# A change to a kernel

A Trainium2 kernel in raw Bass. Each change is traced through the code before it is run; then its result is given, and at the end why.

## The inputs

From the reference program:

~~~python
D_MODEL = 1024
BATCH = 1
SEQ = 512
DEPTH = 1
DEC_BATCH = 1
DEC_SEQ = 32
PAST_LEN = 128
CHUNK = 64
WINDOW = 128
WIN_CHUNKS = WINDOW // CHUNK
BAND = (WIN_CHUNKS + 1) * CHUNK
D_MIX = D_MODEL
HEAD_DIM = 64
N_HEADS = 8
N_KV_HEADS = 2
GQA_GROUP = N_HEADS // N_KV_HEADS
D_ATTN = N_HEADS * HEAD_DIM
D_KV = N_KV_HEADS * HEAD_DIM
D_CONV = D_MIX - D_ATTN
CONV_WIDTH = 3
D_FF = 2816
D_PLE = 256
RMS_EPS = 1e-6
ATTN_SCALE = HEAD_DIM ** -0.5
Q_END = D_ATTN
K_END = Q_END + D_KV
V_END = K_END + D_KV
B_END = V_END + D_CONV
C_END = B_END + D_CONV
D_IN = C_END + D_CONV
kernel_name = 'hymba_swa_sink_shortconv_macaron_ple_step'
_drawn_inputs = setup_inputs
def setup_inputs(seed: int = 0) -> dict:
    key = jax.random.key(seed)
    ks = iter(jax.random.split(key, 40))
    nrm = lambda shape, scale=1.0: jax.random.normal(next(ks), shape, jnp.float32) * scale
    gain = lambda dim: 1.0 + nrm((DEPTH, dim), 0.01)
    return {
        'x_prompt': nrm((BATCH, SEQ, D_MODEL)),
        'x_sample': nrm((DEC_BATCH, DEC_SEQ, D_MODEL)),
        'cache_attn_k': nrm((DEPTH, DEC_BATCH, WINDOW, N_KV_HEADS, HEAD_DIM)),
        'cache_attn_v': nrm((DEPTH, DEC_BATCH, WINDOW, N_KV_HEADS, HEAD_DIM)),
        'cache_conv': nrm((DEPTH, DEC_BATCH, CONV_WIDTH - 1, D_CONV)),
        'p_prompt': nrm((DEPTH, BATCH, SEQ, D_PLE)),
        'p_sample': nrm((DEPTH, DEC_BATCH, DEC_SEQ, D_PLE)),
        'norm_ffn1_pre': gain(D_MODEL),
        'w_ffn1_gate_up': nrm((DEPTH, D_MODEL, 2 * D_FF), D_MODEL ** -0.5),
        'w_ffn1_down': nrm((DEPTH, D_FF, D_MODEL), D_FF ** -0.5),
        'norm_ffn1_post': gain(D_MODEL),
        'norm_mix_pre': gain(D_MODEL),
        'w_in': nrm((DEPTH, D_MODEL, D_IN), D_MODEL ** -0.5),
        'conv_w': nrm((DEPTH, CONV_WIDTH, D_CONV), CONV_WIDTH ** -0.5),
        'attn_sinks': nrm((DEPTH, N_HEADS), 0.5),
        'norm_attn_out': gain(D_ATTN),
        'norm_conv_out': gain(D_CONV),
        'w_out': nrm((DEPTH, D_MIX, D_MODEL), D_MIX ** -0.5),
        'norm_mix_post': gain(D_MODEL),
        'norm_ffn2_pre': gain(D_MODEL),
        'w_ffn2_gate_up': nrm((DEPTH, D_MODEL, 2 * D_FF), D_MODEL ** -0.5),
        'w_ffn2_down': nrm((DEPTH, D_FF, D_MODEL), D_FF ** -0.5),
        'norm_ffn2_post': gain(D_MODEL),
        'norm_ple_pre': gain(D_MODEL),
        'w_ple_gate': nrm((DEPTH, D_MODEL, D_MODEL), D_MODEL ** -0.5),
        'w_ple_proj': nrm((DEPTH, D_PLE, D_MODEL), D_PLE ** -0.5),
        'norm_ple_post': gain(D_MODEL),
    }
def setup_inputs(seed=0):
    import zlib
    import numpy as np
    out = dict(_drawn_inputs(seed))
    spreads = {}
    factors = {'norm_ffn1_pre': 5.996,
     'norm_ffn1_post': 8.0,
     'norm_mix_pre': 3.765,
     'attn_sinks': 64.0,
     'norm_attn_out': 198.06,
     'norm_conv_out': 198.196,
     'norm_mix_post': 46.658,
     'norm_ffn2_pre': 197.291,
     'norm_ffn2_post': 200.0,
     'norm_ple_pre': 171.639,
     'norm_ple_post': 200.0,
     'cache_conv': 4.669}
    for name, (base, spread) in spreads.items():
        noise = np.random.default_rng([zlib.crc32(name.encode()), seed]).standard_normal(out[name].shape)
        drawn = base * np.exp(spread * noise) if base else spread * noise
        out[name] = __import__('jax').numpy.asarray(drawn.astype(out[name].dtype))
    for name, factor in factors.items():
        out[name] = (out[name] * factor).astype(out[name].dtype)
    return out
~~~

## The kernel

This version passes the check below. Parts that the changes do not touch are left out, as marked.

~~~python
from contextlib import ExitStack
import concourse.bass as bass
from concourse import mybir
F32 = mybir.dt.float32
F32R = mybir.dt.float32r
ALU = mybir.AluOpType
ACT = mybir.ActivationFunctionType
AX_X = mybir.AxisListType.X
P = 128
SLOTS = 4
MAXK = 11
A, B = 0, 1
def encoder_layer(nc, t):
    SEQ, D = t["x_prompt"].shape[1:]
    DEC = t["x_sample"].shape[1]
    T = SEQ + DEC
    HT = T // 2
    KD = D // P
    FF = t["w_ffn1_down"].shape[1]
    KF = FF // P
# ... lines 21 to 24 left out
    CHUNK, DH = 64, 64
    SCALE = DH ** -0.5
    EPS = 1e-6
    NCH = SEQ // CHUNK
    TB = SEQ - HT
    XT = SEQ // P + 1
# ... lines 31 to 52 left out
    before = [max([b for b in range(c) if slot_of[b] == slot_of[c]], default=None) for c in range(NCHUNK)]
# ... lines 54 to 67 left out
    BLOCK = {1: (0, 0), 2: (0, 1), 7: (1, 2), 5: (1, 3), 6: (2, 4), 3: (2, 5), 4: (3, 6)}
# ... lines 69 to 91 left out
    TASKS = [(c, p) for p in range(2) for c in range(NCH)] + [("sample", 0)]
    NTASK = len(TASKS)
    MIX_ATTN0 = 10
    ctx = ExitStack()
    with ctx:
        def sb(name, shape, dt=F32):
            return ctx.enter_context(nc.sbuf_tensor(name, shape, dt))
        def sem(name):
            return ctx.enter_context(nc.semaphore(name))
# ... lines 101 to 106 left out
        r = sb("r", [P, KD, T])
# ... lines 108 to 112 left out
        ident = sb("ident", [P, P])
# ... lines 114 to 117 left out
        TILE = T * 4
# ... lines 119 to 121 left out
        LOWER = X_HI_B + 2 * TILE
        UPPER = LOWER + KF * TILE
        X_HI_A = UPPER + KF * TILE
# ... lines 125 to 128 left out
        y_down = at(X_LO, ("y_down", [P, KD, T], F32))
        x_lo = at(X_LO, ("x_lo", [P, KD, T], F32R))
        x_hi_b = at(X_HI_B, ("x_hi_b", [P, 2, T], F32R))
        x_hi_a = at(X_HI_A, ("x_hi_a", [P, KD - 2, T], F32R))
        h_raw = at(LOWER, ("h_raw", [P, KF, T], F32))
        h_lo = at(LOWER, ("h_lo", [P, KF, T], F32R))
        h_hi = at(UPPER, ("h_hi", [P, KF, T], F32R))
        x_hi_up, x_lo_up = at(LOWER + 6 * TILE, ("x_hi_up", [P, KD, T], F32R), ("x_lo_up", [P, KD, T], F32R))
        w_early = [at(LOWER + 2 * TILE, ("w_early0", [P, 2, KD, P], F32R)),
                   at(UPPER + 8 * TILE, ("w_early1", [P, 2, KD, P], F32R)),
                   at(UPPER + 12 * TILE, ("w_early2", [P, 2, KD, P], F32R))]
        raw_up, s31 = at(RAW, ("raw_up", [P, SLOTS, KD, P], F32), ("s31", [P, 2, BLK], F32))
        x12 = at(RAW + SLOTS * KD * P * 4, ("x12", [P, 4, HT], F32))
        w_up, s24_first = at(WEIGHTS, ("w_up", [P, 3, 2, KD, P], F32R), ("s24_first", [P, 2, BLK], F32))
        odd_blocks, even_blocks, kept, s24_rest = at(
            WEIGHTS, ("odd_blocks", [P, 2, 7, BLK], F32R), ("even_blocks", [P, 2, 7, BLK], F32R),
            ("kept", [P, 4, HT], F32), ("s24_rest", [P, 2, BLK], F32))
        w_up3 = at(WEIGHTS + 2 * JOB, ("w_up3", [P, 2, KD, P], F32R))
        t_hi, t_raw = at(UPPER, ("t_hi", [P, 7, 4, HT], F32R), ("t_raw", [P, 7, 4, HT], F32))
        t_lo = at(UPPER + 4 * 7 * HT * 4, ("t_lo", [P, 7, 4, HT], F32R))
        x_tok, g_rows = at(UPPER, ("x_tok", [P, XT, D], F32), ("g_rows", [nrows, P], F32))
        zq, cv, cinp, ac, zk, rs, den = at(
# ... lines 151 to 159 stand in the diff
             ("conv_rows", [P, 2, 2, KA], F32), ("conv_new", [4 * KA, P], F32),
             ("rmix", [P, 2, HT], F32), ("ssm", [P, 4, HT], F32),
             ("sinks", [P, 8], F32), ("sink", [P, 3, 2], F32), ("nsink", [P, 3, 2], F32),
             ("mx", [P, 2, 2], F32), ("nm", [P, 2, 2], F32), ("se", [P, 2, 2], F32), ("es", [P, 2, 2], F32))
        y_out = at(UPPER + 20 * TILE, ("y_out", [P, KD, T], F32))
        LATE = HT % P
        pT_hi, pT_lo, y_ple, p_tok, out_tok, y_gain, rms_tok, rstd_tok, late = at(
            LOWER, ("pT_hi", [P, 2 * KP, T], F32R), ("pT_lo", [P, 2 * KP, T], F32R), ("y_ple", [P, KD, T], F32),
            ("p_tok", [P, XT, T], F32), ("out_tok", [P, XT, D], F32), ("y_gain", [P, KD, T], F32),
            ("rms_tok", [P, XT + 1], F32), ("rstd_tok", [P, XT], F32), ("late", [P, 2, LATE + HT], F32))
        bank = ctx.enter_context(nc.psum_tensor("bank", [P, 4, 512], F32))
        misc = ctx.enter_context(nc.psum_tensor("misc", [P, 4, 512], F32))
        bO, bS, bT = misc[:, 2, :], misc[:, 2, :], misc[:, 3, :]
        scores_at = misc[:, 0:2, 0:3 * CHUNK]
        p_rest = misc[:, 1, 0:KP * DEC]
# ... lines 175 to 190 left out
        def job_blocks(j, part, first, last):
            return (odd_blocks if j % 2 else even_blocks)[:, part, first:last, :]
# ... lines 193 to 211 left out
        w_loaded = [sem(f"w_loaded{s}") for s in range(SLOTS)]
        hi_made, lo_made, half_used = sem("hi_made"), sem("lo_made"), sem("half_used")
        unit_done = sem("unit_done")
        x_in = [sem(f"x_in{i}") for i in range(XT)]
        g_first_in, g_in, cache_in, sink_in, p_in = sem("g_first_in"), sem("g_in"), sem("cache_in"), sem("sink_in"), sem("p_in")
        consts, turned_g, g_made = sem("consts"), sem("turned_g"), sem("g_made")
        x_hi_first = sem("x_hi_first")
        x_turned, r_loaded, r_loaded_act = sem("x_turned"), sem("r_loaded"), sem("r_loaded_act")
        y_scaled, r_ready, x_hi_made, x_ready = sem("y_scaled"), sem("r_ready"), sem("x_hi_made"), sem("x_ready")
        first_squared, squared, summed, sum_done = sem("first_squared"), sem("squared"), sem("summed"), sem("sum_done")
        rooted, inverted = sem("rooted"), sem("inverted")
        g_scaled, gate_act, u_scaled = sem("g_scaled"), sem("gate_act"), sem("u_scaled")
        h_made = sem("h_made")
        x_scaled, t_made = [sem("x_scaled1"), sem("x_scaled2")], [sem("t_made1"), sem("t_made2")]
        t_hi_made, t_lo_made = [sem("t_hi_made1"), sem("t_hi_made2")], [sem("t_lo_made1"), sem("t_lo_made2")]
        s31_made, s24_made = [sem("s31_made1"), sem("s31_made2")], [sem("s24_made1"), sem("s24_made2")]
        block_hi_made = [sem("block_hi_made1"), sem("block_hi_made2")]
        block_lo_made = [sem("block_lo_made1"), sem("block_lo_made2")]
        product_done = [sem("product_done1"), sem("product_done2")]
        p1_kept, u2_kept, u4_kept = ([sem(f"{n}{i}") for i in (1, 2)] for n in ("p1_kept", "u2_kept", "u4_kept"))
        gate_a_made, gate_a_act, gate_b_act = ([sem(f"{n}{i}") for i in (1, 2)]
                                               for n in ("gate_a_made", "gate_a_act", "gate_b_act"))
        up_b_made, up_a_made, h_job_made = ([sem(f"{n}{i}") for i in (1, 2)]
                                            for n in ("up_b_made", "up_a_made", "h_job_made"))
        h_hi_made, h_lo_made = ([sem(f"{n}{i}") for i in (1, 2)] for n in ("h_hi_made", "h_lo_made"))
# ... lines 237 to 242 stand in the diff
        turned_p, probs_turned, pv_done, attn_ready = sem("turned_p"), sem("probs_turned"), sem("pv_done"), sem("attn_ready")
        m_scaled, m_hi_made, m_ready = sem("m_scaled"), sem("m_hi_made"), sem("m_ready")
        p_turned, p_hi_made, p_ready = sem("p_turned"), sem("p_hi_made"), sem("p_ready")
        y_gained, r_turned, r_tok_made = sem("y_gained"), sem("r_turned"), sem("r_tok_made")
        late_padded, late_squared = sem("late_padded"), sem("late_squared")
        y_turned_sample, sample_scaled, sample_made = sem("y_turned_sample"), sem("sample_scaled"), sem("sample_made")
        y_turned, tok_rooted, tok_inverted, out_made = sem("y_turned"), sem("tok_rooted"), sem("tok_inverted"), sem("out_made")
        stored, state_stored, state_moved = sem("stored"), sem("state_stored"), sem("state_moved")
        MIX_UNITS = [(m, h) for g in range(0, len(MIX), 4) for h in (A, B)
                     for m in (("c3", "x3", "c2", "x2") if (g, h) == (12, B) else MIX[g:g + 4])]
        TASKS_A = NCH + (HT - 1) // CHUNK + 1
        OUT_SQUARES = [(kind, h, k) for kind, n in (("y", KD // 2), ("r", KD)) for h in (A, B) for k in range(n)]
        MIX_SQUARES = [(0, k) for k in range(KA)] + [(n, k) for n in (1, 3) for k in (0, 1)] + \
                      [(2, k) for k in range(KA)] + [(n, k) for n in (1, 3) for k in (2, 3)]
# ... lines 257 to 271 stand in the diff
                for s, w in (("down1", "w_ffn1_down"), ("down2", "w_ffn2_down"))}
        w_in = t["w_in"][0].rearrange("(k p) n -> p k n", p=P)
        w_out, w_gate, w_proj = t["w_out"][0], t["w_ple_gate"][0], t["w_ple_proj"][0]
        def chunk_loads(c):
            s, j, slot = stage_of[c], c - C0[stage_of[c]], raw[:, slot_of[c]]
            cols = slice(j * P, j * P + P)
            if s == "mix":
                kind = MIX[j]
                if kind[0] == "q":
                    n = int(kind[1])
                    return [(slot[:, 0:KD, e * DH:(e + 1) * DH],
                             w_in[:, :, e * DA // 2 + n * DH:e * DA // 2 + (n + 1) * DH]) for e in range(2)]
                at = {"k": DA, "v": DA + P}.get(kind)
                if at is None:
                    at = VE + "bcx".index(kind[0]) * DA + int(kind[1]) * P
                return [(slot[:, 0:KD, :], w_in[:, :, at:at + P])]
            if s == "out":
                return [(slot[e * DH:(e + 1) * DH, 0:KA, :],
                         w_out[e * DA // 2:(e + 1) * DA // 2, cols].rearrange("(k p) n -> p k n", p=DH))
# ... lines 291 to 314 left out
        def p_parts(dst, n):
# ... lines 316 to 319 left out
            return [(dst[:, 2 * k, 0:HT], misc[:, 2 + k, 0:HT]), (dst[:, 2 * k + 1, 0:TB], misc[:, 2 + k, HT:SEQ])]
# ... lines 321 to 339 left out
        SHARED = 4
        def own_square_at(k):
            return (tU, sq)[(k - SHARED) // 2][:, k % 2, :]
        def sums_asked(n):
            return n + 1 - sum(own < n for own in OWN_SUMS)
# ... lines 345 to 348 left out
        def _(sp):
# ... lines 350 to 359 left out
            def load_up(s, first, last):
                for c in range(C0[s] + first, C0[s] + last):
# ... lines 362 to 378 left out
            def load_gains():
                rows = "a (k p) -> (a k) p"
                for name in ("norm_ffn1_post", "norm_mix_pre", "norm_mix_post", "norm_ffn2_pre", "norm_ffn2_post",
                             "norm_ple_pre", "norm_ple_post"):
                    sp.dma_start(g_rows[COL[name]:COL[name] + KD, :], t[name].rearrange(rows, p=P)).then_inc(g_in, 16)
                for name, n, src in (("norm_conv_out", KA, t["norm_conv_out"].rearrange(rows, p=P)),
# ... lines 385 to 388 left out
                for e in range(2):
                    sp.dma_start(g_rows[at:at + KA, e * DH:(e + 1) * DH],
                                 t["norm_attn_out"][0, e * DA // 2:(e + 1) * DA // 2].rearrange("(k p) -> k p", p=DH))\
# ... lines 392 to 400 left out
            for s, d in (("up1", "down1"), ("up2", "down2")):
# ... lines 402 to 408 left out
                if s == "up1":
                    mix, flat, rows = C0["mix"], "a b w g d -> (a b w) (g d)", "a b j (k p) -> (a b j k) p"
                    load_short(range(mix, mix + SLOTS))
                    sp.wait_ge(unit_done, U0["mix"])
                    for name, dst in (("k", k_cache), ("v", v_cache)):
# ... lines 414 to 416 left out
                    sp.wait_ge(band_ready, 3)
                    for name, prompt, sample in (("k", k_new[:], k_own[:]), ("v", v_band[:, NCH - 2, :], v_own[:])):
                        sp.dma_start(t[f"new_{name}_prompt"].rearrange(flat), prompt).then_inc(state_stored, 16)
                        sp.dma_start(t[f"new_{name}_sample"].rearrange(flat)[WINDOW - DEC:WINDOW, :], sample)\
# ... lines 421 to 423 left out
                    for name, at in (("prompt", 0), ("sample", 2 * KA)):
                        sp.dma_start(t[f"new_conv_{name}"].rearrange(rows, p=P), conv_new[at:at + 2 * KA, :])\
# ... lines 426 to 432 left out
            for tt in (0, 1, 2, XT - 1, 3):
                dst = t["y_prompt"][0, tt * P:(tt + 1) * P, :] if tt < XT - 1 else t["y_sample"][0]
                for part in range(2):
                    cols = slice(part * D // 2, (part + 1) * D // 2)
# ... lines 437 to 444 left out
        def _(pool):
            nc.gpsimd.memset(ones[:], 1.0).then_inc(consts, 1)
            nc.gpsimd.memset(eps[:], EPS).then_inc(consts, 1)
            nc.gpsimd.memset(ident[:], 0.0).then_inc(consts, 1)
            pool.wait_ge(consts, 3)
            nc.gpsimd.affine_select(out=ident[:], in_=ident[:], compare_op=ALU.not_equal, fill=1.0, base=0,
                                    pattern=[[-1, P]], channel_multiplier=1).then_inc(consts, 1)
            def add(s, dst, first, i=0, per=0):
# ... lines 453 to 456 left out
                if first:
# ... lines 458 to 477 left out
                    run(s, h, per_half, False)
                    run(s + per_half, h, SHARED if h == B and own_sum else KD, True)
                    s += per_half + KD
            def weight_sums(n, s):
                for j in range(NJ):
                    pool.wait_ge(s31_made[n], j + 1)
                    if j > 1:
                        pool.wait_ge(block_lo_made[n], 4 * (j - 1) + 3)
                    a = job_raw(s, j)
                    nc.gpsimd.tensor_tensor(s24(j)[:, 0, :], s31[:, 1, :], a[:, 0, :], ALU.add).then_inc(s24_made[n], 1)
                    pool.wait_ge(s24_made[n], 2 * j + 1)
                    nc.gpsimd.tensor_tensor(s24(j)[:, 1, :], s24(j)[:, 0, :], a[:, 1, :], ALU.add).then_inc(s24_made[n], 1)
            run(SQ0["start"], A, KD, True)
            run(SQ0["start"] + KD, B, KD, True)
            weight_sums(0, "up1")
# ... lines 493 to 498 stand in the diff
            for j, (n, k) in enumerate(MIX_SQUARES):
                add(SQ0["mix"] + j, ssm[:, n, :], k == 0)
            for h in (A, B):
                run(SQ0["out"] + 4 * h, h, 4, True)
            for j, (kind, h, k) in enumerate(OUT_SQUARES):
                if (kind, h) == ("r", A):
                    continue
                add(SQ0["out"] + 8 + j, ssq[:, h, :], kind == "r" and k == 0)
            weight_sums(1, "up2")
            last_group(groups(SQ0["down2"], 2, DOWN_GROUPS), 2, True)
            nc.gpsimd.memset(late[:, :, 0:LATE], 0.0).then_inc(late_padded, 1)
            for g in range(2):
                for h in (A, B):
                    run(SQ0["ple"] + 8 * g + 4 * h, h, 2 if (g, h) == (1, B) else 4, g == 0)
            pool.wait_ge(r_tok_made, XT)
# ... lines 514 to 518 left out
        def _(act):
            def split_hi(c, i=0):
# ... lines 521 to 533 left out
                nc.scalar.activation(chunk_part(c, 0), chunk_raw(c), ACT.Copy).then_inc(hi_made, 1)
# ... lines 535 to 545 left out
            def high(ci, k, h):
                nc.scalar.activation(x_high(ci, k, h), half(r, k, h), ACT.Copy, scale=gain(CHAIN[ci][1], k))\
# ... lines 548 to 563 left out
            def token_hi(n, b):
                act.wait_ge(*((x_scaled[n], 2), (x_scaled[n], 1), (t_made[n], 3), (t_made[n], 2), (t_made[n], 1),
                              (x_scaled[n], 4), (t_made[n], 4))[b])
                nc.scalar.activation(t_hi[:, b], t_raw[:, b], ACT.Copy).then_inc(t_hi_made[n], 1)
            def block_hi(n, s, j, m):
# ... lines 569 to 579 left out
                nc.scalar.activation(job_blocks(j, 0, *SPLITS[m]), split_source(s, j, m), ACT.Copy)\
                    .then_inc(block_hi_made[n], 1)
            def keep_p1(n, j):
# ... lines 583 to 585 left out
                nc.scalar.activation(p1_kept_at, chain_bank(j), ACT.Copy).then_inc(p1_kept[n], 1)
            def keep_u2(n, j):
# ... lines 588 to 590 left out
                nc.scalar.activation(u2_kept_at(j), chain_bank(j), ACT.Copy).then_inc(u2_kept[n], 1)
            def keep_u4(n, j):
# ... lines 593 to 595 left out
                nc.scalar.activation(u4_kept_at, chain_bank(j), ACT.Copy).then_inc(u4_kept[n], 1)
# ... lines 597 to 639 left out
            def hidden_hi(n, h, g):
# ... lines 641 to 648 left out
                nc.scalar.activation(h_hi[:, a:b, h * HT:(h + 1) * HT], h_raw[:, a:b, h * HT:(h + 1) * HT], ACT.Copy)\
                    .then_inc(h_hi_made[n], 1)
            def evacuate(u, y_tile, s, i=0):
                act.wait_ge(unit_done, i * 4 + (u + 1))
                square(psum(u), s, i, 4).then_inc(squared, 1)
                nc.scalar.activation(y_tile, psum(u), ACT.Copy).then_inc(y_ready, 1)
# ... lines 655 to 663 left out
            def p_hi(n):
                act.wait_ge(p_turned, n + 1)
                for dst, src in p_parts(pT_hi, n):
                    i = nc.scalar.activation(dst, src, ACT.Copy)
# ... lines 668 to 736 left out
            def load_r(i):
                act.wait_ge(x_turned, i + 1)
                nc.scalar.activation(r[:, 0:4, i * P:(i + 1) * P],
                                     turned_at[i][:, 0].rearrange("p (k c) -> p k c", k=4), ACT.Copy)\
                    .then_inc(r_loaded_act, 1)
            def first_squares(first, last):
                for k in range(first, last):
# ... lines 744 to 755 left out
            first_squares(4, KD)
            load_r(3)
            act.wait_ge(r_loaded_act, 4)
            act.wait_ge(r_loaded, 5)
            up_stage(0, "up1", "down1", 0, KD, 1)
            down_stage("down1", 1)
            def mix_first():
                chain(1, B, SQ0["mix"] - KD)
                root(SUM0["down1"] + 3, D)
            def softmax_exp(d):
                b, n = d % 2, task_keys(d)
                act.wait_ge(neg_max, d + 1)
                for g in range(2):
                    nc.scalar.activation(probs[:, b, g, 0:n], scores_at[:, g, 0:n], ACT.Exp,
                                         bias=nm[:, b, g:g + 1], scale=SCALE, accum_out=rs[:, b, g:g + 1])
                act.wait_ge(sink_arg, d + 1)
# ... lines 772 to 782 stand in the diff
                    n, k = MIX_SQUARES[j]
                    h, kind = divmod(n, 2)
                    if kind:
                        act.wait_ge(z_ready, MIX_UNITS.index((f"b{k}", h)) + 1)
                    else:
                        act.wait_ge(attn_ready, TASKS_A if h == A else NTASK)
                    square(half(ac, kind * KA + k, h), SQ0["mix"] + j).then_inc(squared, 1)
            def mix_his(n):
                h, kind = divmod(n, 2)
                for k in range(KA):
                    act.wait_ge(m_scaled, n * KA + k + 1)
                    nc.scalar.activation(half(m_hi, kind * KA + k, h), half(ac, kind * KA + k, h), ACT.Copy,
                                         scale=gain("norm_conv_out" if kind else "norm_attn_out", k))\
                        .then_inc(m_hi_made, 1)
            def mix_root(n):
                root(SUM0["mix"] + n, DA)
            c0 = C0["mix"]
            mix_first()
# ... lines 801 to 810 stand in the diff
            nc.scalar.activation(v_own[:], bS[0:DEC, 2 * P:3 * P], ACT.Copy)
            nc.scalar.activation(k_own[:], bS[0:DEC, 3 * P:4 * P], ACT.Copy).then_inc(band_ready, 1)
            for v in range(MIX_ATTN0, len(MIX_UNITS)):
                d = v - MIX_ATTN0
                if 1 <= d <= NTASK:
                    copy_probs(d - 1)
                if d < NTASK:
                    softmax_exp(d)
                if v % 8 >= 4 and v < 32:
                    split_hi(c0 + SLOTS + 4 * (v // 8) + v % 4)
                if v == 25:
                    mix_squares(0, KA)
                if v == 27:
                    mix_squares(KA, 2 * KA)
                if v == 29:
                    mix_squares(2 * KA, 3 * KA)
# ... lines 827 to 840 left out
            nc.scalar.activation(conv_new[:], bT[0:4 * KA, 0:P], ACT.Copy).then_inc(conv_out, 1)
# ... lines 842 to 852 left out
            def highs(first, last):
                for k in range(first, last):
# ... lines 855 to 882 left out
            def ple_square(g):
# ... lines 884 to 889 left out
                for m in range(2):
# ... lines 891 to 894 left out
                    nc.scalar.activation(half(y_gain, 2 * i + m, h), y, ACT.Copy, scale=gain("norm_ple_post", 2 * i + m))\
                        .then_inc(y_gained, 1)
            def copy_r(tt):
                n = token_tile(tt)
                act.wait_ge(r_turned, tt + 1)
                nc.scalar.activation(out_tok[0:n, tt, :].rearrange("p (b c) -> p b c", b=2), misc[0:n, 2:4, :], ACT.Copy)\
# ... lines 901 to 934 left out
            for part in range(2):
                nc.scalar.activation(sample_y(part), out_banks(XT - 1)[0:DEC, part, :], ACT.Copy,
# ... lines 937 to 939 left out
        def _(dve):
# ... lines 941 to 1145 left out
            def p_lo(n):
                dve.wait_ge(p_hi_made, n + 1)
                for (dst, src), (hi, _) in zip(p_parts(pT_lo, n), p_parts(pT_hi, n)):
# ... lines 1149 to 1176 left out
            def rest_of_gains():
                rest = slice(KD, nrows)
# ... lines 1179 to 1205 left out
            nc.vector.tensor_copy(r[:, :, SEQ:T], misc[:, 2, 0:KD * DEC].rearrange("p (k n) -> p k n", k=KD))\
# ... lines 1207 to 1211 left out
            def evacuate(v):
# ... lines 1213 to 1216 left out
                if kind == "v":
                    nc.vector.tensor_tensor(zv[:, h * HT:(h + 1) * HT], ps, scale, ALU.mult).then_inc(z_ready, 1)
                    return
                if kind == "q":
                    q_prompt = zq[:, 0:KA * SEQ].rearrange("p (c k n) -> p k c n", k=KA, n=CHUNK)[:, j]
                    q_sample = zq[:, KA * SEQ:KA * T].rearrange("p (k n) -> p k n", k=KA)[:, j]
                    whole, rest = divmod(HT, CHUNK)
                    if h == A:
                        pieces = [(0, whole * CHUNK, q_prompt[:, 0:whole, :]),
                                  (whole * CHUNK, HT, q_prompt[:, whole, 0:rest])]
                    else:
                        pieces = [(0, CHUNK - rest, q_prompt[:, whole, rest:CHUNK]),
                                  (CHUNK - rest, TB, q_prompt[:, whole + 1:NCH, :]), (TB, HT, q_sample)]
                    for a, b, dst in pieces:
                        src, by = ps[:, a:b], scale[:, a:b]
                        if len(dst.shape) == 3:
                            src, by = (z.rearrange("p (c n) -> p c n", n=CHUNK) for z in (src, by))
# ... lines 1234 to 1246 left out
                for n, (a, b) in enumerate(ranges):
                    token = h * HT + a
                    pad = 2 if token < SEQ else 4
                    if kind == "k":
                        at = token if token < SEQ else SEQ + WINDOW
# ... lines 1252 to 1262 left out
                if kind == "x":
# ... lines 1264 to 1266 left out
                    a, n = (0, HT) if h == A else (HT, T + 2 - HT)
# ... lines 1268 to 1278 left out
            def softmax_max(d):
                b, n, p = d % 2, task_keys(d), 2 if TASKS[d][0] == "sample" else TASKS[d][1]
# ... lines 1281 to 1288 left out
            def softmax_scale(d):
# ... lines 1290 to 1295 left out
                for g in range(2):
                    i = nc.vector.tensor_scalar(probs[:, b, g, 0:n], probs[:, b, g, 0:n], den[:, b, g:g + 1], None,
                                                ALU.mult)
                i.then_inc(probs_ready, 1)
            def attention_out(d):
                c, p = TASKS[d]
                dve.wait_ge(pv_done, d + 1)
                if c == "sample":
                    dst = ac[:, 0:KA, SEQ:T]
                else:
                    dst = ac[:, 2 * p:2 * p + 2, c * CHUNK:(c + 1) * CHUNK]
                nc.vector.tensor_copy(dst, bO[:, 0:P].rearrange("p (t n) -> p t n", n=dst.shape[2]))\
                    .then_inc(attn_ready, 1)
            def mix_scale(n):
                h, kind = divmod(n, 2)
                invert(SUM0["mix"] + n, rmix[:, kind, :])
                for k in range(KA):
                    src = half(ac, kind * KA + k, h)
                    nc.vector.tensor_tensor(src, src, rmix[:, kind, :], ALU.mult).then_inc(m_scaled, 1)
            def mix_los(n):
                h, kind = divmod(n, 2)
                name = "norm_conv_out" if kind else "norm_attn_out"
                for k in range(KA):
                    dve.wait_ge(m_hi_made, n * KA + k + 1)
                    nc.vector.scalar_tensor_tensor(half(m_lo, kind * KA + k, h), half(ac, kind * KA + k, h), gain(name, k),
                                                   half(m_hi, kind * KA + k, h).bitcast(F32), ALU.mult, ALU.subtract)\
                        .then_inc(m_ready, 1)
            def sinks_by_row():
                dve.wait_ge(sink_in, 16)
                for e in range(2):
                    rows = slice(e * DH, (e + 1) * DH)
                    nc.vector.tensor_copy(sink[rows, 0:2, :],
                                          sinks[rows, :].rearrange("r (g p e) -> r e p g", g=2, p=2)[:, e])\
                        .then_inc(sinks_made, 1)
                for q in range(4):
                    rows = slice(q * DEC, (q + 1) * DEC)
                    nc.vector.tensor_copy(sink[rows, 2, :], sinks[rows, q:8:4]).then_inc(sinks_made, 1)
# ... lines 1333 to 1341 left out
            for v in range(4, len(MIX_UNITS)):
# ... lines 1343 to 1352 left out
                if v == 32:
                    for s, at in enumerate((SEQ, T + 2)):
                        i = nc.vector.tensor_copy(conv_rows[:, s], cinp[:, :, at:at + 2].rearrange("p k r -> p r k"))
# ... lines 1356 to 1389 left out
            def token_inverse(k):
# ... lines 1391 to 1393 left out
                cols = slice(whole[0], whole[-1] + 1)
# ... lines 1395 to 1428 left out
        def _(pe):
            def product(u, tiles, hooks=None, marks=None):
                n = len(tiles)
                for k, (c, kk, hi, lo) in enumerate(tiles):
# ... lines 1433 to 1437 left out
                    mm = nc.tensor.matmul(psum(u), wl, hi, start=False, stop=(k == n - 1))
                    if marks and k in marks:
                        mm.then_inc(marks[k], 1)
                mm.then_inc(unit_done, 1)
            def all_sums(n, size=None):
# ... lines 1443 to 1453 left out
                src = ssm[:, k, :] if 0 <= k < 4 else ssq[:, SUM_HALF[n], :]
                nc.tensor.matmul(sum_bank(n), ones[:], src, start=True, stop=True).then_inc(sum_done, 1)
            def add_square(n, k):
                s = SUMMED[n] - KD + k
                first = SHARED if n == SUM0["down2"] + 3 else 0
                if k == first and first:
# ... lines 1460 to 1464 left out
                nc.tensor.matmul(sum_bank(n), ones[:], own_square_at(k) if first else sq[:, s % 2, :],
# ... lines 1466 to 1477 left out
            def lo_pass(u, c, low, h, wait=None):
                for k in range(KD):
                    if wait:
                        wait(k)
                    mm = nc.tensor.matmul(psum(u), chunk_part(c, 0)[:, k, :], low(k, h),
                                          start=False, stop=(k == KD - 1))
                mm.then_inc(unit_done, 1)
            def first_units(units, ci, h, hooks_hi={}, hooks_lo={}, second={}, lead=KD, between=lambda: None):
# ... lines 1486 to 1493 left out
                for n, (u, c, _) in enumerate(units):
# ... lines 1495 to 1513 left out
            def seven(n, s):
                for j, p in SEVEN:
                    split, place = BLOCK[p]
# ... lines 1517 to 1534 left out
                    hi, lo = (job_blocks(j, part, place, place + 1).rearrange("p b (k c) -> p (b k) c", k=4)
# ... lines 1536 to 1538 left out
                    for k in range(4):
# ... lines 1540 to 1543 left out
                        mm = nc.tensor.matmul(out, lo[:, k, :], x_h, start=False, stop=(k == 3), skip_group_check=True)
                    mm.then_inc(product_done[n], 1)
            def up_stage(n, s, ci, hooks_hi, second, n_pre, after_b=lambda: None):
                for h in (A, B):
                    units = [(U0[s] + 2 * p + m, C0[s] + 2 * PAIRS[p][0] + m, lambda p=p, m=m: up_ready(s, p, m))
                             for p in (2 * h, 2 * h + 1) for m in range(2)]
                    if h == A and ci:
                        def high(k, h):
                            return x_high(ci, k, h)
                        def adds(first, last, at):
                            return {at + k - first: lambda k=k: add_square(OWN_SUMS[0], k) for k in range(first, last)}
# ... lines 1555 to 1557 left out
                        for m, (u, c, _) in enumerate(units):
                            lo_pass(u, c, lambda k, h: x_low(ci, k, h), A,
                                    None if m else lambda k: pe.wait_ge(x_ready, 16 * ci + k + 1))
                    elif h == A:
# ... lines 1562 to 1567 left out
                        for m, (u, c, _) in enumerate(units):
# ... lines 1569 to 1580 left out
            def down_group(s, i, n, hooks_b={}):
                for h in (A, B):
                    for m in range(2):
                        u, c = U0[s] + 2 * h + m, C0[s] + 2 * m
                        hooks = hooks_b.get(m) if h == B else None
                        first, order = isinstance(i, int) and i == 0 and h == A and m == 0, list(range(KF))
                        if h == A:
                            pe.wait_ge(lo_made, i * 4 + split_no[c if first else c + 1])
                        if isinstance(i, int) and i == 0:
# ... lines 1590 to 1593 left out
                            if m == 0:
                                order = [k for g in H_ORDER for k in range(*H_GROUPS[g])]
                                hooks = {order.index(a): (lambda v: lambda: pe.wait_ge(h_lo_made[n], v))(
                                             len(H_GROUPS) * h + g + 1) for g, (a, _) in enumerate(H_GROUPS)}
                            if first:
# ... lines 1599 to 1612 left out
            def turn(dst, src, n=P):
                return nc.tensor.transpose(dst, src, ident[0:n, 0:n])
            pe.wait_ge(consts, 4)
            pe.wait_ge(g_first_in, 16)
            turn(bank[:, 0, 0:KD], g_rows[0:KD, :], KD).then_inc(turned_g, 1)
            def turn_x(i):
# ... lines 1619 to 1622 left out
                for k in range(KD):
                    tr = turn(turned_at[i][:, k // 4, k % 4 * P:(k % 4 + 1) * P], x_tok[:, i, k * P:(k + 1) * P])
                tr.then_inc(x_turned, 1)
            def turn_x_sample():
# ... lines 1627 to 1629 left out
                for k in range(KD):
                    tr = turn(misc[:, 2, k * DEC:(k + 1) * DEC], x_tok[0:DEC, XT - 1, k * P:(k + 1) * P], DEC)
                tr.then_inc(x_turned, 1)
# ... lines 1633 to 1638 left out
            def turn_gains():
                pe.wait_ge(g_in, 16 * 12)
                turn(misc[:, 2, 0:nrows], g_rows[:], nrows).then_inc(turned_g, 1)
# ... lines 1642 to 1644 left out
            def scores(d):
                c, p = TASKS[d]
                if d:
                    pe.wait_ge(exp_made, d)
                else:
                    pe.wait_ge(inverted, SUM0["mix"])
                for g in range(2):
                    rows = slice(g * DH, (g + 1) * DH)
                    if c == "sample":
                        q, keys = zq[rows, KA * SEQ:KA * T], zk[rows, SEQ:SEQ + WINDOW + DEC]
                    else:
                        q = zq[rows, (2 * c + p) * P:(2 * c + p + 1) * P]
                        keys = zk[rows, max(c - 2, 0) * CHUNK:(c + 1) * CHUNK]
                    mm = nc.tensor.matmul(scores_at[:, g, 0:task_keys(d)], q, keys, start=True, stop=True)
                mm.then_inc(scored, 1)
            def turn_probs(d):
# ... lines 1661 to 1681 stand in the diff
                    pe.wait_ge(z_ready, 8)
                    for m in range(4):
                        tr = turn(bS[:, m * P:(m + 1) * P], zv[:, m * CHUNK:m * CHUNK + P])
# ... lines 1685 to 1691 stand in the diff
                    turn(bS[:, 0:P], k_cache[:])
                    turn(bS[:, P:2 * P], zk[:, SEQ - WINDOW:SEQ])
                    turn(bS[0:DEC, 2 * P:3 * P], zv[:, SEQ:T])
                    turn(bS[0:DEC, 3 * P:4 * P], zk[:, SEQ + WINDOW:SEQ + WINDOW + DEC]).then_inc(turned_v, 1)
            def mix_ready(v):
                tile, h = MIX_UNITS[v]
                if h == A:
                    pe.wait_ge(lo_made, split_no[C0["mix"] + MIX.index(tile)])
                if v < 4:
                    pe.wait_ge(y_ready, Y0["down1"] + 2 * KD - 3 + v)
                else:
                    pe.wait_ge(z_ready, v - 3)
            for h in (A, B):
                units = [(U0["mix"] + v, C0["mix"] + v % 4, lambda v=v: mix_ready(v)) for v in range(4 * h, 4 * h + 4)]
                if h == A:
                    first_units(units, 1, A, second={0: lambda: (all_sums(n0 + 1), all_sums(n0 + 2))})
                else:
                    first_units(units, 1, B, lead=LEAD, between=lambda: all_sums(n0 + 3))
            for v, (tile, h) in list(enumerate(MIX_UNITS))[8:]:
                mix_ready(v)
                product(U0["mix"] + v, x_tiles(1, C0["mix"] + MIX.index(tile), h))
                if v in (8, 9):
                    turn_kv(v - 8)
                d = v - MIX_ATTN0
                if d == 0:
                    pe.wait_ge(band_ready, 3)
                if 0 <= d < NTASK:
                    scores(d)
                if 1 <= d <= NTASK:
                    turn_probs(d - 1)
                if 2 <= d < NTASK + 2:
                    weigh(d - 2)
                if v in (30, 34, 35):
                    all_sums(SUM0["mix"] + (30, 34, 35).index(v))
                if v == 33:
                    pe.wait_ge(rows_made, 1)
                    pe.wait_ge(probs_turned, NTASK)
                    turn(bT[0:4 * KA, 0:P], conv_rows[:].rearrange("p s r k -> p (s r k)")).then_inc(conv_turned, 1)
            def out_ready(v):
                if v % 8 < 4:
                    pe.wait_ge(lo_made, split_no[C0["out"] + v // 8 * 4 + v % 4])
                if v < 4:
                    pe.wait_ge(z_ready, len(MIX_UNITS) - 3 + v)
                else:
                    pe.wait_ge(y_ready, Y0["out"] + v - 3)
            def m_high(k, h):
                return half(m_hi, k, h)
            n1 = SUM0["out"]
            for v in range(2 * KD):
                i, h, pos = v // 8, v % 8 // 4, v % 4
                if i == 0 and pos == 0:
# ... lines 1743 to 1753 left out
                    for n, (u, c, _) in enumerate(units):
                        lo_pass(u, c, lambda k, h: half(m_lo, k, h), h, None if n else lambda k: pe.wait_ge(
                            m_ready, 8 * h + k + 1))
                if i:
                    out_ready(v)
                    c = C0["out"] + 4 + pos
                    product(U0["out"] + v, [(c, k, half(m_hi, k, h), half(m_lo, k, h)) for k in range(KD)],
                            {4: lambda: all_sums(n1)} if v == 12 else None)
            up_stage(1, "up2", 2, {}, {}, n1 + 3)
            def turn_p():
                pe.wait_ge(p_in, 32)
                for k in range(KP):
                    tr = turn(p_rest[:, k * DEC:(k + 1) * DEC], p_tok[0:DEC, XT - 1, k * P:(k + 1) * P], DEC)
                tr.then_inc(p_turned, 1)
                for part in range(KP):
                    for i in range(XT - 1):
                        tr = turn(misc[:, 2 + part, i * P:(i + 1) * P], p_tok[:, i, part * P:(part + 1) * P])
                    tr.then_inc(p_turned, 1)
# ... lines 1772 to 1782 left out
            def turn_r(tt):
# ... lines 1784 to 1789 left out
                for k in range(KD):
                    tr = turn(misc[0:n, 2 + k // 4, k % 4 * P:(k % 4 + 1) * P], r[:, k, tt * P:tt * P + n])
                tr.then_inc(r_turned, 1)
            def turn_y(tt, ks):
# ... lines 1794 to 1803 left out
                for k in ks:
                    tr = turn(out_banks(tt)[0:n, k // 4, k % 4 * P:(k % 4 + 1) * P], y_gain[:, k, tt * P:tt * P + n])
                if last:
                    tr.then_inc(y_turned if tt < XT - 1 else y_turned_sample, 1)
            def token_sum(tt, part, first, last):
# ... lines 1809 to 1811 left out
                return nc.tensor.matmul(token_sum_at(tt)[0:n], src, ones[:, 0:1], start=first, stop=last)
            def first_token_sums():
                pe.wait_ge(summed, SUMMED[SUM0["ple"]])
                pe.wait_ge(r_tok_made, XT)
                for tt in (0, 1):
                    mm = token_sum(tt, 0, True, True)
                mm.then_inc(sum_done, 1)
            def last_token_sums():
# ... lines 1820 to 1828 left out
                for part in range(3):
                    mm = token_sum(4, part, part == 0, part == 2)
                mm.then_inc(sum_done, 1)
            for g, (i, h) in enumerate(PLE_UNITS):
# ... lines 1833 to 1835 left out
                if i == 0:
# ... lines 1837 to 1842 left out
                    for n, (u, c, _) in enumerate(gates):
                        lo_pass(u, c, lambda k, h: x_low(3, k, h), h, None if n else lambda k: pe.wait_ge(x_ready, 48 + 8 * h + k + 1))
                else:
                    for m, (u, c, ready) in enumerate(gates):
# ... lines 1847 to 1871 left out
def kernel(**inputs):
# ... lines 1873 to 1889 left out
    return tuple(result[name] for name, _ in outs)
~~~

## The check

Each version is built for the chip and then run in the instruction-level simulator with its race detector on. The run must end, and the outputs must be finite and agree with the reference within bounds. A version can fail by a data race, a semaphore race, a deadlock, NaN or inf, wrong values, a read of memory that it has not written, or a refusal by the build. The simulator fills memory that was never written with NaN and refuses most reads of bytes that still belong to an earlier tile. The race detector takes semaphore waits and drains, with what follows from them, as order. Queue order serves between TensorE's matmuls and transposes, except in the row-tile case below; on another engine it does not order a compute instruction's write after an earlier compute instruction's read, whatever the distance. It also counts as data races, when nothing orders them, two engines on one PSUM bank and 32-partition quadrant, reads included; two matmuls from different row tiles of one tiling mode into one bank and quadrant; and two Pool instructions in which different Q7 cores both read or both write the same 16 partitions, the cores being counted from each operand's start partition. A wait on an engine's compute instruction covers its earlier compute instructions. Most reads of SBUF or PSUM bytes last written under another tensor's name are refused, padding included.

## Change 1, to the kernel above

~~~diff
--- before.py
+++ after.py
@@ -151,9 +151,9 @@
             LOWER, ("zq", [P, KA * T], F32), ("cv", [P, KA, T + 2], F32), ("cinp", [P, KA, T + 4], F32),
             ("ac", [P, KD, T], F32), ("zk", [P, T + WINDOW], F32), ("rs", [P, 2, 2], F32), ("den", [P, 2, 2], F32))
         m_lo = at(X_LO, ("m_lo", [P, KD, T], F32R))
-        (m_hi, zv, v_band, probs, probs_t, k_cache, v_cache, k_new, k_own, v_own, conv_rows, conv_new, rmix, ssm,
+        (m_hi, zv, v_band, v_mixed, probs, probs_t, k_cache, v_cache, k_new, k_own, v_own, conv_rows, conv_new, rmix, ssm,
          sinks, sink, nsink, mx, nm, se, es) = at(
-             UPPER, ("m_hi", [P, KD, T], F32R), ("zv", [P, T], F32), ("v_band", [P, NCH, P], F32),
+             UPPER, ("m_hi", [P, KD, T], F32R), ("zv", [P, T], F32), ("v_band", [P, NCH - 1, P], F32), ("v_mixed", [P, NCH - 2, P], F32),
              ("probs", [P, 2, 2, 3 * CHUNK], F32), ("probs_t", [P, 2, 4, P], F32),
              ("k_cache", [P, P], F32), ("v_cache", [P, P], F32), ("k_new", [P, P], F32),
              ("k_own", [DEC, P], F32), ("v_own", [DEC, P], F32),
@@ -237,6 +237,7 @@
         y_ready = sem("y_ready")
         z_ready, z_part, conv_step = sem("z_ready"), sem("z_part"), sem("conv_step")
         rows_made, padded, sinks_made = sem("rows_made"), sem("padded"), sem("sinks_made")
+        corners_cleared = sem("corners_cleared")
         turned_v, band_ready, conv_turned, conv_out = sem("turned_v"), sem("band_ready"), sem("conv_turned"), sem("conv_out")
         scored, max_made, neg_max, sink_arg = sem("scored"), sem("max_made"), sem("neg_max"), sem("sink_arg")
         exp_made, den_made, den_inv, probs_ready = sem("exp_made"), sem("den_made"), sem("den_inv"), sem("probs_ready")
@@ -257,15 +258,15 @@
         def task_keys(d):
             c = TASKS[d][0]
             return WINDOW + DEC if c == "sample" else min(c + 1, 3) * CHUNK
+        def three_chunks(d):
+            return TASKS[d][0] not in ("sample", 0, 1)
         def segments(d):
             c = TASKS[d][0]
             if c == "sample":
                 return [(0, WINDOW, 0, v_cache[:]), (WINDOW, DEC, 1, v_own[:])]
             if c == 0:
                 return [(0, CHUNK, 1, v_band[0:CHUNK, 0])]
-            if c == 1:
-                return [(0, P, 0, v_band[:, 0])]
-            return [(0, P, 0, v_band[:, c - 2]), (P, CHUNK, 1, v_band[0:CHUNK, c])]
+            return [(0, P, 0, v_band[:, 0])]
         up = {s: t[w][0].rearrange("(k p) (h f c) -> h f p k c", p=P, h=2, c=P)
               for s, w in (("up1", "w_ffn1_gate_up"), ("up2", "w_ffn2_gate_up"))}
         down = {s: t[w][0].rearrange("(j k p) (m c) -> m j p k c", j=2, p=P, c=P)
@@ -493,6 +494,7 @@
             last_group(groups(SQ0["down1"], 2, DOWN_GROUPS), 2)
             pool.wait_ge(unit_done, U0["mix"])
             nc.gpsimd.memset(cinp[:, :, 0:2], 0.0).then_inc(padded, 1)
+            nc.gpsimd.memset(v_mixed[:], 0.0).then_inc(corners_cleared, 1)
             at = COL["cache_conv"]
             nc.gpsimd.tensor_copy(cinp[:, :, SEQ + 2:SEQ + 4],
                                   gT[:, at:at + 2 * KA].rearrange("p (r k) -> p k r", r=2)).then_inc(padded, 1)
@@ -772,11 +774,14 @@
                 nc.scalar.activation(es[:, b, :], se[:, b, :], ACT.Exp).then_inc(exp_made, 1)
             def copy_probs(d):
                 act.wait_ge(turned_p, d + 1)
-                segs = segments(d)
-                for n, (_, rows, place, _) in enumerate(segs):
-                    a = nc.scalar.activation(
-                        probs_t[0:rows, d % 2, 2 * place:2 * place + 2, :],
-                        bT[0:rows, 2 * place * P:(2 * place + 2) * P].rearrange("p (g q) -> p g q", g=2), ACT.Copy)
+                if three_chunks(d):
+                    a = nc.scalar.activation(probs_t[:, d % 2, 0:3, :],
+                                             bT[:, 0:3 * P].rearrange("p (n q) -> p n q", n=3), ACT.Copy)
+                else:
+                    for _, rows, place, _ in segments(d):
+                        a = nc.scalar.activation(
+                            probs_t[0:rows, d % 2, 2 * place:2 * place + 2, :],
+                            bT[0:rows, 2 * place * P:(2 * place + 2) * P].rearrange("p (g q) -> p g q", g=2), ACT.Copy)
                 a.then_inc(probs_turned, 1)
             def mix_squares(first, last):
                 for j in range(first, last):
@@ -801,10 +806,17 @@
             for j in range(4):
                 split_hi(c0 + SLOTS + j)
             act.wait_ge(turned_v, 1)
-            nc.scalar.activation(v_band[:, 0:4, :], bS.rearrange("p (m c) -> p m c", m=4), ACT.Copy).then_inc(band_ready, 1)
+            first4, last4 = (b.rearrange("p (m c) -> p m c", m=4) for b in (bS, bT))
+            own, other = slice(0, CHUNK), slice(CHUNK, P)
+            nc.scalar.activation(v_band[:, 0:4, :], first4, ACT.Copy)
+            act.wait_ge(corners_cleared, 1)
+            nc.scalar.activation(v_mixed[own, 0:2, 0:DH], first4[own, 2:4, 0:DH], ACT.Copy)
+            nc.scalar.activation(v_mixed[other, 1:5, DH:P], first4[other, 0:4, DH:P], ACT.Copy).then_inc(band_ready, 1)
             act.wait_ge(turned_v, 2)
-            nc.scalar.activation(v_band[:, 4:7, :], bT[:, 0:3 * P].rearrange("p (m c) -> p m c", m=3), ACT.Copy)
-            nc.scalar.activation(v_band[0:CHUNK, 7, :], bT[0:CHUNK, 3 * P:4 * P], ACT.Copy).then_inc(band_ready, 1)
+            nc.scalar.activation(v_band[:, 4:7, :], last4[:, 0:3], ACT.Copy)
+            nc.scalar.activation(v_mixed[own, 2:6, 0:DH], last4[own, 0:4, 0:DH], ACT.Copy)
+            nc.scalar.activation(v_mixed[other, 0, DH:P], last4[other, 3, DH:P], ACT.Copy)
+            nc.scalar.activation(v_mixed[other, 5, DH:P], last4[other, 0, DH:P], ACT.Copy).then_inc(band_ready, 1)
             act.wait_ge(turned_v, 3)
             nc.scalar.activation(zk[:, SEQ:SEQ + WINDOW], bS[:, 0:P], ACT.Copy)
             nc.scalar.activation(k_new[:], bS[:, P:2 * P], ACT.Copy)
@@ -1661,21 +1673,34 @@
                 pe.wait_ge(probs_ready, d + 1)
                 if d:
                     pe.wait_ge(probs_turned, d)
-                for first, rows, place, _ in segments(d):
-                    for g in range(2):
-                        at = (2 * place + g) * P
-                        tr = turn(bT[0:rows, at:at + P], probs[:, d % 2, g, first:first + rows])
+                if three_chunks(d):
+                    both = probs[:, d % 2].rearrange("p g k -> p (g k)")
+                    for n in range(3):
+                        tr = turn(bT[:, n * P:(n + 1) * P], both[:, n * P:(n + 1) * P])
+                else:
+                    for first, rows, place, _ in segments(d):
+                        for g in range(2):
+                            at = (2 * place + g) * P
+                            tr = turn(bT[0:rows, at:at + P], probs[:, d % 2, g, first:first + rows])
                 tr.then_inc(turned_p, 1)
             def weigh(d):
                 pe.wait_ge(probs_turned, d + 1)
                 if d:
                     pe.wait_ge(attn_ready, d)
-                segs = segments(d)
-                for n, (_, rows, place, values) in enumerate(segs):
+                if three_chunks(d):
+                    c = TASKS[d][0]
+                    nc.tensor.matmul(bO[:, 0:P], v_mixed[:, c - 2, :], probs_t[:, d % 2, 1, :], start=True, stop=False)
                     for g in range(2):
-                        mm = nc.tensor.matmul(bO[g * DH:(g + 1) * DH, 0:P], values[:, g * DH:(g + 1) * DH],
-                                              probs_t[0:rows, d % 2, 2 * place + g, :],
-                                              start=(n == 0), stop=(n == len(segs) - 1))
+                        rows = slice(g * DH, (g + 1) * DH)
+                        mm = nc.tensor.matmul(bO[rows, 0:P], v_band[:, c - 2 + g, rows], probs_t[:, d % 2, 2 * g, :],
+                                              start=False, stop=True)
+                else:
+                    segs = segments(d)
+                    for n, (_, rows, place, values) in enumerate(segs):
+                        for g in range(2):
+                            mm = nc.tensor.matmul(bO[g * DH:(g + 1) * DH, 0:P], values[:, g * DH:(g + 1) * DH],
+                                                  probs_t[0:rows, d % 2, 2 * place + g, :],
+                                                  start=(n == 0), stop=(n == len(segs) - 1))
                 mm.then_inc(pv_done, 1)
             def turn_kv(part):
                 if part == 0:
@@ -1685,7 +1710,8 @@
                     tr.then_inc(turned_v, 1)
                     for m in range(4, 7):
                         tr = turn(bT[:, (m - 4) * P:(m - 3) * P], zv[:, m * CHUNK:m * CHUNK + P])
-                    turn(bT[0:CHUNK, 3 * P:4 * P], zv[:, 7 * CHUNK:SEQ]).then_inc(turned_v, 1)
+                    turn(bT[0:CHUNK, 3 * P:4 * P], zv[:, 7 * CHUNK:SEQ])
+                    nc.tensor.matmul(bT[CHUNK:P, 3 * P:4 * P], zv[:, 0:CHUNK], ident[:], start=True, stop=True).then_inc(turned_v, 1)
                 else:
                     pe.wait_ge(band_ready, 1)
                     pe.wait_ge(cache_in, 32)
~~~

### Trace

**1. The hunks.**
- Layout tuple at `UPPER`: `v_band` goes from 8 to 7 slots, `v_mixed` `[P, 6, P]` is new, and everything after it shifts.
- New semaphore `corners_cleared`.
- New `three_chunks(d)`; `segments` loses its two-segment case.
- Pool: `memset(v_mixed[:])`, which increments `corners_cleared`.
- ACT `copy_probs`: one copy of `bT[:, 0:3P]` into `probs_t[:, b, 0:3]`.
- ACT band copies: additional copies from `bS` and `bT` into `v_mixed`, with `band_ready` moved to the last copy of each group.
- PE `turn_probs`: three full 128-wide transposes.
- PE `weigh`: one full matmul with `start=True`, then two half-column matmuls with `start=False`.
- PE `turn_kv`: a matmul into `bT[CHUNK:P, 3P:4P]`, which takes over the `turned_v` increment.

**2. Space at `UPPER`.** T = 544, so TILE = 2176 bytes.
- `m_hi` ends at 17408, `zv` at 19584, `v_band` (7 × 512) at 23168, `v_mixed` (3072) at 26240.
- `probs` ends at 29312, `probs_t` at 33408, the five 512-byte tiles at 35968.
- `conv_rows` (64) and `conv_new` (512) end at 36544, `rmix` at 38720, `ssm` at 43072.
- The seven small tiles add 144 bytes, or 224 if each were rounded to 32.

The end is at most 43296. `y_out` begins at 20 × 2176 = 43520, so the tuple still stays below it.

**3. New overlaps in the `UPPER` region.** `w_early1` covers 17408 to 25600 and `w_early2` covers 26112 to 34304. Before the change these lay over `zv`, `v_band`, `probs`, `probs_t`, the caches, the stored tiles, `conv_rows` and the start of `rmix`. Now they lie over `zv`, `v_band`, `v_mixed`, `probs`, `probs_t`, `k_cache` and most of `v_cache`. The new member, `v_mixed`, is last read by the same `weigh` calls as `v_band`, and the sample task's `weigh` reads `v_cache` and `probs_t` after them. `k_new`, `k_own`, `v_own`, `conv_rows`, `conv_new` and `rmix` leave the range. The waits before the writes to `w_early` are left out; among the printed lines no later reader of these tiles enters its range.

**4. Does the Pool memset run over bytes still in use?** The bytes 23168 to 26240 held `h_hi` of down1, and `t_hi` before it. The memset follows `pool.wait_ge(unit_done, U0["mix"])`, which the last down1 product meets, so the PE reads are over, and the ACT and DVE work those products waited for precedes them. `x_tok` and `g_rows` end at 20992. The question closes on that wait.

**5. Memset against the ACT writes.** `act.wait_ge(corners_cleared, 1)` stands before the first `v_mixed` write; there is one increment and one value. The Pool memset waits for nothing that ACT does later: `unit_done` reaches `U0["mix"]` without mix-stage increments, and the last adds ahead of it in Pool's queue wait for squares that ACT makes in `mix_first()`, before this wait. No cycle appears. GpSimd writes SBUF only, which is legal.

**6. `turn_kv(0)`.** Blocks m = 0..3 go to `bS`, holding chunks m (rows 0–63) and m+1 (rows 64–127). Blocks 4..6 go to `bT`, and chunk 7 to `bT[0:64, 3P:4P]`. The new matmul has `lhsT = zv[:, 0:64]` and `rhs = ident`, so it gives `zv[:, 0:64].T`: 64 rows by 128 columns, chunk 0, at partitions 64–127. K is 128 and the output starts at 64, a legal column tile that the old `weigh` also used for g = 1. Does its `start=True` destroy the transposes beside it? The Trainium skill's PSUM page says `first_mm` clears bits and leaves data, so their data stays. Its increment is the last in PE order and covers them.

**7. ACT fills, by slot m.** The required content is rows 0–63, columns 0–63 = chunk m+2, and rows 64–127, columns 64–127 = chunk m.
- `v_mixed[own, 0:2]` takes `first4[own, 2:4]`: chunks 2, 3.
- `v_mixed[own, 2:6]` takes `last4[own, 0:4]`: chunks 4 to 7.
- `v_mixed[other, 1:5]` takes `first4[other, 0:4]`: chunks 1 to 4.
- `v_mixed[other, 0]` takes `last4[other, 3]`: chunk 0.
- `v_mixed[other, 5]` takes `last4[other, 0]`: chunk 5.

All twelve corners are filled, and the other twelve keep the memset's zeros. Source and destination partitions agree in every copy.

**8. Bank reuse around the copies.** `turn_kv(1)` overwrites `bS` after `pe.wait_ge(band_ready, 1)`. That increment now sits on the third copy out of `bS`, so all three reads are covered. The `bT` copies end with `band_ready` 2, and PE waits for 3 at d = 0, before any `turn_probs`. SP also waits for 3 and reads `v_band[:, NCH - 2, :]`, slot 6, the last of seven.

**9. `turn_probs` for c ≥ 2.** `both` is 384 columns: g0 keys 0–191, then g1 keys 0–191.
- Block 0 is g0 keys 0–127.
- Block 1 has g0 keys 128–191 on rows 0–63 and g1 keys 0–63 on rows 64–127.
- Block 2 is g1 keys 64–191.

`task_keys` is 192 there, so exp and `softmax_scale` fill every column. All of `bT[:, 0:384]` is written before ACT reads it. `pe.wait_ge(probs_turned, d)` protects the earlier `bT` contents.

**10. `weigh`, c = 2, 5 and 7.** The first matmul uses `v_mixed[:, c-2]`: slots 0, 3, 5. Block 1 then gives g0 × chunk c into rows 0–63 and g1 × chunk c-2 into rows 64–127, as step 7 lays out. Next, g = 0 uses `v_band[:, c-2]` (chunks c-2, c-1) with block 0, and g = 1 uses `v_band[:, c-1]` (chunks c-1, c) with block 2. At c = 7 that is slot 6, in bounds. Every key is counted once per head group.

**11. Accumulation state in `bO`.** Does the full-width start followed by two `start=False` halves add correctly? `first_mm` on 128 partitions clears all four quadrants of the bank and sets the bits for columns 0–127. Each half covers two whole quadrants with set bits, so it adds. The halves are disjoint in quadrants, and each ends with `stop=True`. All three use K = 128, one row tile, so queue order serves. A group check keyed to the exact output rather than the region would object; no printed line shows one.

**12. `probs_t` reuse.** ACT writes buffer d % 2 after `turned_p` reaches d+1. In the PE queue `weigh(d-2)` runs at iteration d and `turn_probs(d)` at d+1, so that wait covers the older reads. For c = 0 and c = 1, and the sample task, the old code runs with the matching segments; the change between kinds touches slots 0–2 or 2–3, each written before it is read. Slot 3 is unused for three chunks.

**13. Operand types and counts.** `v_mixed`, `probs_t`, `zv` and `ident` are all F32, as the replaced operands were. `turned_p`, `probs_turned` and `pv_done` still rise by one per task.

**14. Weighing.** No fault was met. The riskiest access is the `start=False` accumulation onto a wider started region, closed by `nc.tensor.matmul(bO[:, 0:P], v_mixed[:, c - 2, :], ..., start=True, stop=False)`, which sets every bit the halves need. The new `v_mixed` reads are closed by `corners_cleared` and `band_ready` 3. The forecast is a pass, with a small residue for a group check and the unseen `w_early` waits.

Verdict before the run: it passes the check (chance of passing: 86 in 100).

### Result

The version passed the check. It also gave the right result on a Trainium2 chip.

## Why change 1 passed

A near version failed with a data race:

~~~text
RaceCondition: Serialization hazard (Pool instruction with Q7 core 4 writing SBUF partitions 64-79 then Pool instruction with Q7 core 0 writing SBUF partitions 64-79): the earlier instruction is Pool instruction #92 and engine Pool is only synchronized with Pool instructions through #90 when the current instruction issues; two Q7 cores both reading, or both writing, the same 16 SBUF partitions at the same time can corrupt data and hang the Pool engine (seen on trn2 hardware). Make the Pool engine wait for the earlier instruction's completion before it issues the current one.
Earlier instruction:
[cut]
~~~

From that version to this one:

~~~diff
--- before.py
+++ after.py
@@ -495,6 +495,5 @@
             pool.wait_ge(unit_done, U0["mix"])
             nc.gpsimd.memset(cinp[:, :, 0:2], 0.0).then_inc(padded, 1)
-            nc.gpsimd.memset(v_mixed[0:CHUNK, :, DH:P], 0.0).then_inc(corners_cleared, 1)
-            nc.gpsimd.memset(v_mixed[CHUNK:P, :, 0:DH], 0.0).then_inc(corners_cleared, 1)
+            nc.gpsimd.memset(v_mixed[:], 0.0).then_inc(corners_cleared, 1)
             at = COL["cache_conv"]
             nc.gpsimd.tensor_copy(cinp[:, :, SEQ + 2:SEQ + 4],
@@ -811,4 +810,5 @@
             own, other = slice(0, CHUNK), slice(CHUNK, P)
             nc.scalar.activation(v_band[:, 0:4, :], first4, ACT.Copy)
+            act.wait_ge(corners_cleared, 1)
             nc.scalar.activation(v_mixed[own, 0:2, 0:DH], first4[own, 2:4, 0:DH], ACT.Copy)
             nc.scalar.activation(v_mixed[other, 1:5, DH:P], first4[other, 0:4, DH:P], ACT.Copy).then_inc(band_ready, 1)
@@ -1742,5 +1742,4 @@
                 if d == 0:
                     pe.wait_ge(band_ready, 3)
-                    pe.wait_ge(corners_cleared, 2)
                 if 0 <= d < NTASK:
                     scores(d)
~~~

The version holds because one full-height instruction clears the corners: `nc.gpsimd.memset(v_mixed[:], 0.0).then_inc(corners_cleared, 1)`. The near version used two memsets, on `v_mixed[0:CHUNK, :, DH:P]` and then `v_mixed[CHUNK:P, :, 0:DH]`, with no wait between them.

By the check's rule the cores count from the operand's start partition. The earlier instruction has core 4 on partitions 64–79, so its operand starts at 0 and reaches that far; `v_mixed[0:CHUNK]` stops at 63. The operand with core 0 on partitions 64–79 starts at 64; among the lines that differ only `v_mixed[CHUNK:P]` does. The earlier one, Pool instruction #92, is likely the full-height `memset(cinp[:, :, 0:2], 0.0)`, whose core 4 writes those partitions. The message does not name the operands. The race is over cores, since the bytes differ. With `v_mixed[:]` starting at 0, every core keeps its own partitions, as in the neighbouring `cinp` instructions.

Clearing the whole tile brings a second need: the memset now also covers the corners that ACT fills. `act.wait_ge(corners_cleared, 1)` before the first `v_mixed` copy orders that, and PE inherits it through `pe.wait_ge(band_ready, 3)`. No run of the whole-tile memset without that wait is shown.

The trace in hindsight. The forecast was right. Step 5 decided the ACT order: one increment, one value, the wait before the first `v_mixed` write. Steps 7, 10 and 11, on corners, keys and accumulation, agree with the code and the result.

Step 4 asked only whether old bytes were still in use; it left out the Pool core map between the new memset and the `cinp` instructions beside it, the risk that the near version met. The full-height operand closes it.

Step 3's ranges hold on a recount: `v_cache` spans 33920 to 34432, so `w_early2` covers 384 of its 512 bytes. Step 1 says that `segments` loses its two-segment case; it loses only the one for c ≥ 2, and the sample task keeps its two. Step 12's "slots 0–2 or 2–3" is incomplete: c = 1 uses slots 0–1 and the sample task 0–3; each is still written before it is read.

The result settles step 11's doubt over a group check. Step 3's `w_early` waits rested on left-out lines; the run shows no race there.

To carry over. When a Pool instruction is added beside others with no wait between, compare the start partitions of their operands, not only their bytes: a start at 64 after a full-height write puts different Q7 cores on the same 16 partitions.
